# A change to a kernel

A Trainium2 kernel in Tile for eight cores. Each change is traced through the code before it is run; then its result is given, and at the end why.

## The inputs

From the reference program:

~~~python
D_MODEL = 2048
BATCH = 1
SEQ = 256
DEPTH = 1
N_HEADS = 8
HEAD_DIM = 128
N_KV_HEADS = 2
ATTN_WIDTH = N_HEADS * HEAD_DIM
KV_WIDTH = N_KV_HEADS * HEAD_DIM
IDX_HEADS = 16
IDX_DIM = 64
TOPK_MAX = 256
Q_BLOCK = 128
N_BUCKETS = 32
MAX_DISTANCE = 128
POOL_WINDOWS = (2, 4, 8, 16)
N_POOL_GROUPS = 4
POOL_WIDTH = 1024
POOL_GROUP = POOL_WIDTH // N_POOL_GROUPS
PEER_HEADS = 8
PEER_KEYS = 128
PEER_QDIM = 256
PEER_TOPK = 16
N_EXPERTS = PEER_KEYS * PEER_KEYS
PEER_CHUNK = 128
EPS = 1e-6
NEG = -1e30
SPLITS = (ATTN_WIDTH, KV_WIDTH, KV_WIDTH, IDX_HEADS * IDX_DIM, IDX_DIM, IDX_HEADS, POOL_WIDTH, D_MODEL, D_MODEL)
IN_WIDTH = sum(SPLITS)
kernel_name = 'hybrid_dsa_pool_peer_block'
_drawn_inputs = setup_float32
def setup_float32(seed: int = 0) -> dict:
    key = jax.random.key(0)
    ks = jax.random.split(key, 20)
    f32 = jnp.float32
    nrm = lambda k, shape, s: jax.random.normal(k, shape, f32) * s
    return {
        'x': nrm(ks[0], (BATCH, SEQ, D_MODEL), 1.0),
        'c': nrm(ks[1], (BATCH, D_MODEL), 1.0),
        'w_ada': nrm(ks[2], (DEPTH, D_MODEL, 6 * D_MODEL), 0.5 * D_MODEL ** -0.5),
        'b_ada': nrm(ks[3], (DEPTH, 6 * D_MODEL), 0.01),
        'g_norm1': 1.0 + nrm(ks[4], (DEPTH, D_MODEL), 0.05),
        'g_norm2': 1.0 + nrm(ks[5], (DEPTH, D_MODEL), 0.05),
        'w_in': nrm(ks[6], (DEPTH, D_MODEL, IN_WIDTH), D_MODEL ** -0.5),
        'g_q': 1.0 + nrm(ks[7], (DEPTH, HEAD_DIM), 0.05),
        'g_k': 1.0 + nrm(ks[8], (DEPTH, HEAD_DIM), 0.05),
        'rel_bias': nrm(ks[9], (N_BUCKETS, N_HEADS), 0.5),
        'pool_w': nrm(ks[10], (DEPTH, N_POOL_GROUPS, POOL_GROUP, POOL_GROUP), POOL_GROUP ** -0.5),
        'pool_scale': 1.0 + nrm(ks[11], (DEPTH, POOL_WIDTH), 0.05),
        'w_attn_br': nrm(ks[12], (DEPTH, ATTN_WIDTH, D_MODEL), ATTN_WIDTH ** -0.5),
        'w_pool_br': nrm(ks[13], (DEPTH, POOL_WIDTH, D_MODEL), POOL_WIDTH ** -0.5),
        'w_out': nrm(ks[14], (DEPTH, D_MODEL, D_MODEL), D_MODEL ** -0.5),
        'w_peer_q': nrm(ks[15], (DEPTH, D_MODEL, PEER_HEADS * PEER_QDIM), D_MODEL ** -0.5),
        'peer_keys': nrm(ks[16], (DEPTH, PEER_HEADS, 2, PEER_KEYS, PEER_QDIM // 2), (PEER_QDIM // 2) ** -0.5),
        'peer_u': nrm(ks[17], (DEPTH, N_EXPERTS, D_MODEL), D_MODEL ** -0.5),
        'peer_v': nrm(ks[18], (DEPTH, N_EXPERTS, D_MODEL), PEER_HEADS ** -0.5),
    }
def setup_float32(seed=0):
    import zlib
    import numpy as np
    out = dict(_drawn_inputs(seed))
    spreads = {}
    factors = {'b_ada': 5.24,
     'g_norm1': 4.403,
     'g_norm2': 15.885,
     'g_q': 8.0,
     'g_k': 8.0,
     'rel_bias': 3.022,
     'pool_scale': 6.214}
    for name, (base, spread) in spreads.items():
        noise = np.random.default_rng([zlib.crc32(name.encode()), seed]).standard_normal(out[name].shape)
        drawn = base * np.exp(spread * noise) if base else spread * noise
        out[name] = __import__('jax').numpy.asarray(drawn.astype(out[name].dtype))
    for name, factor in factors.items():
        out[name] = (out[name] * factor).astype(out[name].dtype)
    return out
def setup_inputs():
    return {k: jnp.asarray(v).astype(jnp.bfloat16) for k, v in setup_float32(0).items()}
~~~

## The kernel

This version passes the check below. Parts that the changes do not touch are left out, as marked.

~~~python
import math
import numpy as np
import concourse.bass as bass
from concourse import mybir
F32 = mybir.dt.float32
BF16 = mybir.dt.bfloat16
U32 = mybir.dt.uint32
ALU = mybir.AluOpType
ACTF = mybir.ActivationFunctionType
AX = mybir.AxisListType
GROUPS = [list(range(8))]
EPS = 1e-6
ZP = 272
DEPTH = 2
def input_shard_spec():
    c = ("core_a", "core_b", "hbm")
    return {
        "w_attn_br": (None, None, c),
        "w_pool_br": (None, None, c),
        "w_out": (None, None, c),
        "w_peer_q": (None, None, c),
        "peer_keys": (None, c, None, None, None),
# ... lines 23 to 27 left out
    }
def _bucket(dist):
    n = np.maximum(dist, 0)
    nf = np.maximum(n, 1).astype(np.float32)
    large = 16 + (np.log(nf / np.float32(16)) / math.log(8) * 16).astype(np.int32)
    return np.where(n < 16, n, np.minimum(large, 31))
def _tables():
    k = np.arange(512)
    onehot = (_bucket(255 - k)[None, :] == np.arange(32)[:, None]).astype(np.float32)
    q, s = np.arange(256)[:, None], np.arange(256)[None, :]
    causal = np.where(s <= q, 0.0, -1e30).astype(np.float32)
    band = np.zeros((8, 256, 256), np.float32)
    for r in range(8):
        w = (2, 4, 8, 16)[r // 2]
        for t in range(256):
            st = max(t + 1 - w, 0)
            band[r, st : t + 1, t] = np.float32(1.0) / np.float32(t + 1 - st)
            band[r, t, t] -= 1.0
    iot = np.broadcast_to(np.arange(128, dtype=np.float32)[:, None], (128, 8)).reshape(1, 1024)
    eye = np.eye(128, dtype=np.float32)
    sel = np.zeros((128, 2, 32), np.float32)
    for r in range(8):
        for t in range(2):
            sel[r * 16 + np.arange(16), t, t * 16 + np.arange(16)] = 1.0
    pair = np.eye(16, dtype=np.float32).reshape(16, 8, 2).transpose(1, 0, 2).copy()
    return onehot, causal, band, iot, np.concatenate([eye, eye[::-1], sel.reshape(128, 64)], 1), pair
def kernel(tc, ins, outs):
# ... lines 55 to 60 left out
    iot_d = nc.inline_tensor(iot_np, name="tb_iota")
    eye_d = nc.inline_tensor(eye_np, name="tb_eye")
    pair_d = nc.inline_tensor(pair_np, name="tb_pair")
    toep_d = nc.dram_tensor("toep_scratch", [1, 512], F32)
    pid = nc.sync.partition_id()
    from contextlib import ExitStack, nullcontext
    with ExitStack() as es:
        P = es.enter_context(tc.tile_pool(name="persist", bufs=1))
        W = es.enter_context(tc.tile_pool(name="work", bufs=2))
        PS = es.enter_context(tc.tile_pool(name="ps", bufs=3, space=bass.MemoryType.PSUM))
        FI = es.enter_context(tc.tile_pool(name="fi", bufs=2, space=bass.MemoryType.PSUM))
        TU = es.enter_context(tc.tile_pool(name="tu", bufs=2, space=bass.MemoryType.PSUM))
        TR = es.enter_context(tc.tile_pool(name="tr", bufs=1, space=bass.MemoryType.PSUM))
        def mmt():
            return PS.tile([128, 512], F32, name="mm", tag="mm")
        def fit():
            return FI.tile([128, 512], F32, name="fi", tag="fi")
        def p(name, shape, dt=F32):
            return P.tile(shape, dt, name=name)
        def f256(name, shape=(128, 256)):
            return W.tile(list(shape), F32, name=name, tag="f256", bufs=7)
        def g256(name, shape=(128, 256)):
            return W.tile(list(shape), F32, name=name, tag="g256", bufs=3)
        R = es.enter_context(tc.tile_pool(name="overlay", bufs=1))
        sizes = {F32: 4, BF16: 2, U32: 4}
        mid = [92672]
        def ov(off, name, shape, dt=F32, bufs=1):
            return R.tile(shape, dt, name=name, offset=off, bufs=bufs)
        def md(name, shape, dt=F32):
            n = int(np.prod(shape[1:])) * sizes[dt]
            t = ov(mid[0], name, shape, dt)
            mid[0] += -(-n // 32) * 32
            assert mid[0] <= 119296, mid[0]
            return t
        bulkq = []
        def bulk(out, in_):
            d = nc.sync.dma_start(out=out, in_=in_)
            if len(bulkq) >= DEPTH:
                tc.add_manual_dep(
                    d.ins, bulkq[-DEPTH].ins.name,
                    mybir.DependencyInfo(mybir.DependencyClass.Sync, mybir.DependencyReason.DATA),
                    reason="bounded load queue",
                )
            bulkq.append(d)
        def bulk_j(dst, src, n=2):
            m = dst.shape[1] // n
            for i in range(n):
                bulk(dst[:, i * m : i * m + m, :], src[:, i * m : i * m + m, :])
        m1_all = p("m1_all", [128, 8, 4])
        sc_all = p("sc_all", [128, 2, 256])
# ... lines 111 to 116 left out
        ) as cc:
            sems = iter(cc.sems)
            def bcast(dst, src, **kw):
                s = next(sems)
                inc = cc.remote_dma_broadcast_einops(dst, src, remote_sem=s, **kw)
                cc.wait_inc(s, inc, acquire=[dst])
            c_sb = p("c_sb", [128, 16], BF16)
            nc.sync.dma_start(out=c_sb[:], in_=ins["c"][0].rearrange("(p j) -> p j", j=16))
# ... lines 125 to 130 left out
            sel = eyes[:, 256:320].rearrange("p (t q) -> p t q", t=2)
            identb = p("identb", [128, 128], BF16)
            nc.vector.tensor_copy(identb[:], ident)
            ones = p("ones", [128, 128])
            nc.vector.memset(ones[:], 1.0)
            epsc = p("epsc", [128, 1])
            nc.vector.memset(epsc[:], EPS)
            wada = ins["w_ada"][0].rearrange("(p j) c -> p j c", j=16)
            def load_ada(m, t):
                bulk_j(t, wada[:, :, bass.ds(pid * 256 + 2048 * m, 256)])
                return t
            def ada_buf(i):
                return ov(76288 + 8192 * (i % 2), f"ada{i}", [128, 16, 256], BF16)
            prow = p("prow", [128, 128], BF16)
# ... lines 145 to 156 left out
            x_own = md("x_own", [128, 2, 256], BF16)
            nc.sync.dma_start(
                out=x_own[:], in_=ins["x"][0].rearrange("(t p) d -> p t d", p=128)[:, :, bass.ds(pid * 256, 256)]
            )
            win = ins["w_in"][0].rearrange("(j p) c -> p j c", p=128)
            wi = ov(16384, "wi", [128, 16, 208], BF16)
            bulk_j(wi[:, :, 0:128], win[:, :, bass.ds(pid * 128 + 1536, 128)])
            bulk(wi[:, :, 128:208], win[:, :, 2560:2640])
            pair = p("pair", [128, 2])
# ... lines 166 to 179 left out
            def load_u(b):
                uns[b] = W.tile([128, 2048], BF16, name="un", tag="un", bufs=4)
                bulk(uns[b][:], uview[:, b, :])
# ... lines 183 to 195 left out
            bulk_j(wo, ins["w_out"][0].rearrange("(k p) c -> p k c", p=128))
            bulk_j(wpq, ins["w_peer_q"][0].rearrange("(k p) c -> p k c", p=128))
            adas[3] = load_ada(3, ada_buf(4))
            oh = ov(64000, "oh", [32, 512])
            nc.gpsimd.dma_start(out=oh[:], in_=onehot_d[:, :])
            relb = p("relb", [32, 1], BF16)
            with nc.allow_non_contiguous_dma(reason="one column"):
                nc.gpsimd.dma_start(out=relb[:], in_=ins["rel_bias"][:, :])
            relf = p("relf", [32, 1])
            nc.vector.tensor_copy(relf[:], relb[:])
            kn = p("kn", [128, 2, 128], BF16)
            nc.gpsimd.dma_start(out=kn[:], in_=ins["peer_keys"][0, 0].rearrange("t n d -> n t d"))
            pw = p("pw", [128, 2, 128], BF16)
            nc.gpsimd.dma_start(out=pw[:], in_=ins["pool_w"][0, 0].rearrange("(t p) e -> p t e", p=128))
            cf = p("cf", [128, 16])
            nc.scalar.activation(cf[:], c_sb[:], ACTF.Silu)
# ... lines 212 to 214 left out
            pt_ps = TR.tile([128, 128], BF16, name="trp", tag="tr")
# ... lines 216 to 219 left out
            def ada_part(ms, ps):
                for m in ms:
                    for h in range(2):
                        o = (h * 6 + m) * 2
                        for j in range(16):
                            nc.tensor.matmul(
                                ps[:, o : o + 2], adas[m][:, j, h * 128 : h * 128 + 128], cs[:, j, :],
                                start=(j == 0), stop=(j == 15),
                            )
                lo, n = min(ms), len(ms)
                psv = ps[:, 0:24].rearrange("p (h m u) -> p h m u", h=2, m=6)[:, :, lo : lo + n, :]
                dst = mod[:].rearrange("p (h m) -> p h m", h=2)[:, :, lo : lo + n]
                bb = pt[:, 0:12].rearrange("p (h m) -> p h m", h=2)[:, :, lo : lo + n]
                tmp = W.tile([128, 2, n], F32, name="adat", tag="adat")
                nc.vector.tensor_tensor(tmp[:], bb, psv[:, :, :, 0], ALU.add)
                nc.vector.tensor_add(dst, tmp[:], psv[:, :, :, 1])
            ada_part([0, 1], mmt())
            m1 = p("m1", [128, 4])
            nc.vector.tensor_copy(
# ... lines 239 to 241 left out
            ps = fit()
            nc.tensor.matmul(ps[0:1, 0:512], relf[:], oh[:], start=True, stop=True)
            trow = ov(66048, "trow", [1, 512])
            nc.scalar.copy(trow[:], ps[0:1, 0:512])
            nc.scalar.dma_start(out=toep_d[:, :], in_=trow[:])
            bias = md("bias", [128, 2, 256])
            for t in range(2):
                nc.scalar.dma_start(
                    out=bias[:, t, :],
                    in_=bass.AP(tensor=toep_d, offset=128 - 128 * t, ap=[[1, 128], [1, 256]]),
                )
            junk = ov(59904, "junk", [128, 2048], BF16)
            ssx = p("ssx", [128, 2])
            for t in range(2):
                nc.scalar.activation(junk[:], x_nat[:, t, :], ACTF.Square, accum_out=ssx[:, t : t + 1])
            rst = p("rst", [128, 2])
            nc.vector.tensor_scalar(rst[:], ssx[:], 1.0 / 2048, EPS, ALU.mult, ALU.add)
            nc.scalar.activation(rst[:], rst[:], ACTF.Sqrt)
            nc.vector.reciprocal(rst[:], rst[:])
            rbp = mmt()
            for t in range(2):
                dg = W.tile([128, 128], F32, name="dg", tag="dg")
# ... lines 264 to 268 left out
            for j0 in range(0, 16, 4):
                tp = TU.tile([128, 4, 256], BF16, name="trx", tag="tu")
                for j in range(4):
                    for t in range(2):
                        nc.tensor.transpose(
                            tp[:, j, t * 128 : t * 128 + 128],
                            x_nat[:, t, (j0 + j) * 128 : (j0 + j) * 128 + 128], identb[:],
                        )
                nc.vector.tensor_tensor(
                    xh[:, j0 : j0 + 4, :], tp[:], rb[:].unsqueeze(1).to_broadcast([128, 4, 256]), ALU.mult
                )
# ... lines 280 to 305 left out
            iw_ps = TR.tile([128, 2, 2], F32, name="iwp", tag="tr")
# ... lines 307 to 326 left out
            scm = md("scm", [32, 256])
            sc_ps = mmt()
            for t in range(2):
                nc.tensor.matmul(sc_ps[0:32, 0:256], sel[:, t, :], sc_all[:, t, :], start=(t == 0), stop=(t == 1))
            nc.vector.tensor_tensor(scm[:], sc_ps[0:32, 0:256], cau[:], ALU.add)
            cur = scm
            m8 = p("m8", [32, 8, 8])
            for i in range(8):
                nc.vector.max(m8[:, i, :], cur[:])
                if i < 7:
                    nxt = W.tile([32, 256], F32, name="scw", tag="f256", bufs=7)
# ... lines 338 to 341 left out
            mkb = md("mkb", [32, 256], BF16)
            nc.vector.tensor_scalar(mkb[:], scm[:], thr[:], -1e30, ALU.is_lt, ALU.mult)
            bcast(mk_all[:], mkb[:], repeat="R (t p) s -> S (R p) t s", sizes={"p": 16})
            lastmm = [None]
            def colmajor(wt, c0, srcs):
                ps = fit()
                n = len(srcs) * 16
                i = 0
                for j in range(16):
                    for src in srcs:
                        lastmm[0] = nc.tensor.matmul(
                            ps[:, 0:256], wt[:, j, c0 : c0 + 128], src[:, j, :], start=(i == 0), stop=(i == n - 1)
                        )
                        i += 1
                return ps
            qk = []
            for i, col in ((0, 31), (1, 32)):
                with tc.issue_after(idx_last.ins):
                    ps = colmajor(wq, i * 128, (hh, hl))
                raw = md(f"qkr{i}", [128, 256])
                nc.vector.tensor_copy(raw[:], ps[:, 0:256])
                sq = g256("sq")
# ... lines 364 to 397 left out
            gate_last = []
            sg = md("sg", [128, 4, 256])
            for i in range(4):
                with tc.issue_after(v_last.ins):
                    ps = colmajor(wg, i * 128, (hh,))
                gate_last.append(lastmm[0])
                nc.scalar.activation(sg[:, i, :], ps[:, 0:256], ACTF.Sigmoid)
            oT_ps = mmt()
            pTs = md("pTs", [128, 2, 256], BF16)
            for t in range(2):
                ps = mmt()
                nc.tensor.matmul(ps[:, 0:256], flip, bias[:, t, :], start=True, stop=False)
                nc.tensor.matmul(
                    ps[:, 0:256], qnT[:, t * 128 : t * 128 + 128], knT[:], start=False, stop=True
                )
                lg = f256("lg")
                mx = W.tile([128, 1], F32, name="mx", tag="mx")
# ... lines 415 to 419 left out
                sm = W.tile([128, 1], F32, name="sm", tag="sm")
                nc.scalar.activation(pe[:], lg[:], ACTF.Exp, bias=mx[:], accum_out=sm[:])
                nc.vector.reciprocal(sm[:], sm[:])
                pb = W.tile([128, 256], BF16, name="pb", tag="pb")
                nc.vector.tensor_scalar_mul(pb[:], pe[:], sm[:])
                tp = TR.tile([128, 2, 128], BF16, name="trp2", tag="tr")
                for s_ in range(2):
                    nc.tensor.transpose(tp[:, s_, :], pb[:, s_ * 128 : s_ * 128 + 128], identb[:])
                nc.vector.tensor_copy(pTs[:, :, t * 128 : t * 128 + 128], tp[:])
            for s_ in range(2):
                nc.tensor.matmul(oT_ps[:, 0:256], v_sb[:, s_, :], pTs[:, s_, :], start=(s_ == 0), stop=(s_ == 1))
            o_snd = md("o_snd", [128, 256], BF16)
            nc.scalar.copy(o_snd[:], oT_ps[:, 0:256])
            bcast(o_all[:], o_snd[:], repeat="R p t -> S p R t")
            with tc.issue_after(gate_last[3].ins):
                ada_part([2], fit())
                ada_part([4], fit())
                ada_part([3], fit())
            a2 = p("a2", [128, 2])
            modv = mod[:].rearrange("p (h m) -> p h m", h=2)
            nc.vector.scalar_tensor_tensor(a2[:], modv[:, :, 4], 1.0, pt[:, 28:30], ALU.add, ALU.mult)
            xo = md("xo", [128, 2, 256])
            tpx = TU.tile([128, 2, 256], BF16, name="trxo", tag="tu")
            for h in range(2):
                for t in range(2):
                    nc.tensor.transpose(
                        tpx[:, h, t * 128 : t * 128 + 128], x_own[:, t, h * 128 : h * 128 + 128], identb[:]
                    )
            nc.vector.tensor_copy(xo[:], tpx[:])
            kT = p("kT", [128, 2, 128])
            tpk = TU.tile([128, 2, 128], BF16, name="trk", tag="tu")
            for i in range(2):
                nc.tensor.transpose(tpk[:, i, :], kn[:, i, :], identb[:])
            nc.vector.tensor_copy(kT[:], tpk[:])
        zh_all = ov(65536, "zh_all", [128, 2, 8, ZP], BF16)
        zl_all = ov(74240, "zl_all", [128, 2, 8, ZP], BF16)
        mg_all = ov(82944, "mg_all", [128, 8, 2, 256], BF16)
        ss_all = p("ss_all", [8, 256])
        ls_all = p("ls_all", [128, 3, 32], BF16)
        with tc.collective(
            replica_groups=GROUPS, sems=7, shared_outs=[mg_all[:], zh_all[:], zl_all[:], ss_all[:], ls_all[:]]
        ) as cc:
# ... lines 462 to 464 left out
            for dh in range(2):
                ps = mmt()
                for k in range(8):
                    nc.tensor.matmul(
                        ps[:, 0:256], wpb[:, k, dh * 128 : dh * 128 + 128], pl_all[:, k, :], start=(k == 0), stop=(k == 7)
                    )
                t1 = f256("t1m")
                nc.vector.tensor_tensor(t1[:], ps[:, 0:256], sg[:, 2 + dh, :], ALU.mult)
                t1s.append(t1)
            for dh in range(2):
                ps = mmt()
                for k in range(8):
                    y_last = nc.tensor.matmul(
                        ps[:, 0:256], wab[:, k, dh * 128 : dh * 128 + 128], o_all[:, k, :], start=(k == 0), stop=(k == 7)
                    )
                t2 = f256("t2m")
                nc.vector.tensor_tensor(t2[:], ps[:, 0:256], sg[:, dh, :], ALU.mult)
                nc.vector.tensor_add(mg[:, dh, :], t2[:], t1s[dh][:])
            bcast(mg_all[:], mg[:], repeat="R p h t -> S p R h t")
            x1 = p("x1", [128, 2, 256])
# ... lines 485 to 491 left out
            for h in range(2):
# ... lines 493 to 498 left out
                nc.vector.scalar_tensor_tensor(
                    x1[:, h, :], ps[:, 0:256], modv[:, h, 2:3], xo[:, h, :], ALU.mult, ALU.add
# ... lines 501 to 530 left out
            for i in range(2):
                ps = pps[i]
                nc.vector.tensor_tensor(pqT[:, i, :], ps[:, 0:256], r2[:], ALU.mult)
                bc = W.tile([128, 1], F32, name="bc", tag="bc")
                nc.vector.tensor_copy(bc[:], ps[:, 256:257])
                nc.vector.tensor_scalar_add(pqT[:, i, :], pqT[:, i, :], bc[:])
            iot8 = p("iot8", [128, 128, 8], BF16)
            for i in range(4):
                iot32 = g256("iot32", [128, 32, 8])
                nc.sync.dma_start(
                    out=iot32[:].rearrange("p n t -> p (n t)"),
                    in_=iot_d[:, i * 256 : i * 256 + 256].to_broadcast([128, 256]),
                )
                nc.gpsimd.tensor_copy(iot8[:, i * 32 : i * 32 + 32, :], iot32[:])
            iota16 = p("iota16", [128, 2, 16, 16], BF16)
            nc.gpsimd.tensor_copy(
                iota16[:].rearrange("p i k a -> p (i k) a"), iot8[:, 0:16, 0].unsqueeze(1).to_broadcast([128, 32, 16])
            )
            ls_snd = p("ls_snd", [16, 3, 256], BF16)
            for t in range(2):
# ... lines 551 to 558 left out
                v16 = W.tile([128, 2, 16], F32, name="v16", tag="v16")
                i16 = W.tile([128, 2, 16], U32, name="i16", tag="i16")
# ... lines 561 to 563 left out
                for i in range(2):
                    s2 = W.tile([128, 128], F32, name="sw", tag="sw")
# ... lines 566 to 579 left out
                b16 = W.tile([128, 16], F32, name="b16", tag="b16")
                p16 = W.tile([128, 16], U32, name="p16", tag="p16")
# ... lines 582 to 587 left out
                ab = W.tile([128, 2, 16], U32, name="ab", tag="ab")
                nc.vector.tensor_scalar(ab[:, 0, :], p16[:], 4, None, ALU.logical_shift_right)
                nc.vector.tensor_scalar(ab[:, 1, :], p16[:], 15, None, ALU.bitwise_and)
                abf = W.tile([128, 2, 16], F32, name="abf", tag="abf")
                nc.vector.tensor_copy(abf[:], ab[:])
                i16f = W.tile([128, 2, 16], F32, name="i16f", tag="i16f")
                nc.vector.tensor_copy(i16f[:], i16[:])
                lst = W.tile([128, 3, 16], BF16, name="lst", tag="lst")
                eq = W.tile([128, 2, 16, 16], F32, name="eq", tag="eq", bufs=1)
# ... lines 597 to 604 left out
                nb = W.tile([128, 1], F32, name="nb", tag="nb")
                nc.vector.tensor_scalar_mul(nb[:], b16[:, 0:1], -1.0)
                ge = W.tile([128, 16], F32, name="ge", tag="ge")
                gs = W.tile([128, 1], F32, name="gs", tag="gs")
# ... lines 609 to 611 left out
                tp = TR.tile([16, 3, 128], BF16, name="trl", tag="tr")
# ... lines 613 to 616 left out
        g_all = ov(119296, "g_all", [128, 8, 16, 32], BF16)
# ... lines 618 to 627 left out
        ) as cc:
            sems = iter(cc.sems)
            aT = ov(92672, "aT", [128, 16, 256], BF16)
            uT = []
            for b in range(16):
                if b >= 4:
                    load_u(b)
                ut_b = ov(4096 * b, f"uT{b}", [128, 16, 128], BF16)
                for half in range(2):
                    tp = TU.tile([128, 8, 128], BF16, name="tru", tag="tu")
                    anchor = gate_last[1] if b < 4 else y_last if b < 6 else wo_last if b < 9 else pq_last
                    with tc.issue_after(anchor.ins):
                        for k in range(8):
                            kk = half * 8 + k
                            nc.tensor.transpose(tp[:, k, :], uns[b][:, kk * 128 : kk * 128 + 128], identb[:])
                    dst = ut_b[:, half * 8 : half * 8 + 8, :]
                    if half and b < 9:
                        nc.vector.tensor_copy(dst, tp[:])
                    else:
                        nc.scalar.copy(dst, tp[:])
                uT.append(ut_b)
            uT_mm = []
            for b in range(16):
                ps = mmt()
                for h in range(2):
                    for r in range(8):
                        um = nc.tensor.matmul(
                            ps[:, 0:257], uT[b][:, r * 2 + h, :], zh_all[:, h, r, 0:257],
                            start=(h + r == 0), stop=(h * 8 + r == 15),
                        )
                uT_mm.append(um)
                ub = W.tile([128, 1], F32, name="ub", tag="ub")
                nc.vector.tensor_copy(ub[:], ps[:, 256:257])
                ut = g256("ut")
                nc.vector.tensor_tensor(ut[:], ps[:, 0:256], r2[:], ALU.mult)
                nc.scalar.activation(aT[:, b, :], ut[:], ACTF.Gelu, bias=ub[:])
            adas[5] = load_ada(5, ov(109056, "ada5l", [128, 16, 256], BF16))
            vview = ins["peer_v"][0].rearrange("(b p) d -> p b d", p=128)
            vb = {}
            order = (12, 13, 14, 15, 0, 1, 2, 3, 4, 5, 6, 7, 8, 9, 10, 11)
            for b in order:
                off = 4096 * b if b < 12 else 74240 + 4096 * (b - 12)
                vb[b] = ov(off, f"v{b}", [128, 8, 2, 128], BF16)
                bulk(vb[b][:].rearrange("p r h c -> p (r h c)"), vview[:, b, :])
            with tc.issue_after(uT_mm[7].ins):
                ada_part([5], fit())
            gt_ps = fit()
            for h in range(2):
                dg = W.tile([128, 128], F32, name="dg2", tag="dg")
                nc.vector.tensor_scalar_mul(dg[:], ident, modv[:, h, 5:6])
                nc.tensor.matmul(gt_ps[:, h * 128 : h * 128 + 128], ones[:], dg[:], start=True, stop=True)
            gtb = ov(118272, "gtb", [128, 256])
            nc.scalar.copy(gtb[:], gt_ps[:, 0:256])
            x1_ps = fit()
            for t in range(2):
                for h in range(2):
                    nc.tensor.transpose(
                        x1_ps[:, t * 256 + h * 128 : t * 256 + h * 128 + 128], x1[:, h, t * 128 : t * 128 + 128], ident
                    )
            x1t = p("x1t", [128, 2, 256])
            nc.scalar.copy(x1t[:], x1_ps[:].rearrange("p (t c) -> p t c", t=2))
# ... lines 689 to 692 left out
                def lrow(l):
                    return ls_all[:, l, t0 : t0 + 8].unsqueeze(1).to_broadcast([128, 128, 8])
# ... lines 695 to 709 left out
            for b in order:
# ... lines 711 to 714 left out
            for i, (h, t0, n) in enumerate(pieces):
                snd = ov((109056, 113152, 115200)[i], f"po_snd{i}", [128, 8, n], BF16)
                for r in range(8):
                    ps = mmt()
# ... lines 719 to 723 left out
                    if r % 2:
                        nc.vector.tensor_copy(snd[:, r, :], ps[:, 0:n])
                    else:
                        nc.scalar.copy(snd[:, r, :], ps[:, 0:n])
                bcast(po_red[i][:], snd[:], rearrange="R p S t -> S p R t")
                nt = n // 128
                o_fin = ov((117248, 117760, 118016)[i], f"o_fin{i}", [128, nt, 128], BF16)
                fps = FI.tile([128, nt, 128], F32, name="fin", tag="fi")
# ... lines 732 to 743 left out
                for t in range(nt):
                    lo = t0 + t * 128
                    nc.sync.dma_start(
# ... lines 747 to 749 left out
~~~

## The check

Each version is built for the chip and then run in the instruction-level simulator with its race detector on. The run must end, and the outputs must be finite and agree with the reference within bounds. A version can fail by a data race, a semaphore race, a deadlock, NaN or inf, wrong values, a read of memory that it has not written, or a refusal by the build. The simulator fills memory that was never written with NaN and refuses most reads of bytes that still belong to an earlier tile. Tile gives a tile its slot at its first write; tiles of one tag take their slots in the order in which the code first writes them, while other ready work may be reordered; a deadlock over slots is found when the kernel is built. The race detector takes semaphore waits and drains, with what follows from them, as order. Queue order serves between TensorE's matmuls and transposes, except in the row-tile case below; on another engine it does not order a compute instruction's write after an earlier compute instruction's read, whatever the distance. It also counts as data races, when nothing orders them, two engines on one PSUM bank and 32-partition quadrant, reads included; two matmuls from different row tiles of one tiling mode into one bank and quadrant; and two Pool instructions in which different Q7 cores both read or both write the same 16 partitions, the cores being counted from each operand's start partition. A wait on an engine's compute instruction covers its earlier compute instructions. Most reads of SBUF or PSUM bytes last written under another tensor's name are refused, padding included.

## Change 1, to the kernel above

~~~diff
--- before.py
+++ after.py
@@ -1,4 +1,5 @@
 import math
+import ml_dtypes
 import numpy as np
 import concourse.bass as bass
 from concourse import mybir
@@ -33,7 +34,7 @@
     return np.where(n < 16, n, np.minimum(large, 31))
 def _tables():
     k = np.arange(512)
-    onehot = (_bucket(255 - k)[None, :] == np.arange(32)[:, None]).astype(np.float32)
+    onehot = (_bucket(255 - k)[None, :] == np.arange(32)[:, None]).astype(ml_dtypes.bfloat16)
     q, s = np.arange(256)[:, None], np.arange(256)[None, :]
     causal = np.where(s <= q, 0.0, -1e30).astype(np.float32)
     band = np.zeros((8, 256, 256), np.float32)
@@ -43,7 +44,7 @@
             st = max(t + 1 - w, 0)
             band[r, st : t + 1, t] = np.float32(1.0) / np.float32(t + 1 - st)
             band[r, t, t] -= 1.0
-    iot = np.broadcast_to(np.arange(128, dtype=np.float32)[:, None], (128, 8)).reshape(1, 1024)
+    iot = np.broadcast_to(np.arange(128, dtype=np.float32)[:, None], (128, 8)).reshape(1, 1024).astype(ml_dtypes.bfloat16)
     eye = np.eye(128, dtype=np.float32)
     sel = np.zeros((128, 2, 32), np.float32)
     for r in range(8):
@@ -61,7 +62,7 @@
     iot_d = nc.inline_tensor(iot_np, name="tb_iota")
     eye_d = nc.inline_tensor(eye_np, name="tb_eye")
     pair_d = nc.inline_tensor(pair_np, name="tb_pair")
-    toep_d = nc.dram_tensor("toep_scratch", [1, 512], F32)
+    toep_d = nc.dram_tensor("toep_scratch", [1, 512], BF16)
     pid = nc.sync.partition_id()
     from contextlib import ExitStack, nullcontext
     with ExitStack() as es:
@@ -131,6 +132,8 @@
             sel = eyes[:, 256:320].rearrange("p (t q) -> p t q", t=2)
             identb = p("identb", [128, 128], BF16)
             nc.vector.tensor_copy(identb[:], ident)
+            flipb = p("flipb", [128, 128], BF16)
+            nc.vector.tensor_copy(flipb[:], flip)
             ones = p("ones", [128, 128])
             nc.vector.memset(ones[:], 1.0)
             epsc = p("epsc", [128, 1])
@@ -157,6 +160,14 @@
             x_own = md("x_own", [128, 2, 256], BF16)
             nc.sync.dma_start(
                 out=x_own[:], in_=ins["x"][0].rearrange("(t p) d -> p t d", p=128)[:, :, bass.ds(pid * 256, 256)]
+            )
+            iot8 = p("iot8", [128, 128, 8], BF16)
+            nc.sync.dma_start(
+                out=iot8[:].rearrange("p n t -> p (n t)"), in_=iot_d[:, :].to_broadcast([128, 1024])
+            )
+            iota16 = p("iota16", [128, 2, 16, 16], BF16)
+            nc.gpsimd.tensor_copy(
+                iota16[:].rearrange("p i k a -> p (i k) a"), iot8[:, 0:16, 0].unsqueeze(1).to_broadcast([128, 32, 16])
             )
             win = ins["w_in"][0].rearrange("(j p) c -> p j c", p=128)
             wi = ov(16384, "wi", [128, 16, 208], BF16)
@@ -196,16 +207,15 @@
             bulk_j(wo, ins["w_out"][0].rearrange("(k p) c -> p k c", p=128))
             bulk_j(wpq, ins["w_peer_q"][0].rearrange("(k p) c -> p k c", p=128))
             adas[3] = load_ada(3, ada_buf(4))
-            oh = ov(64000, "oh", [32, 512])
+            adas[5] = load_ada(5, ada_buf(5))
+            oh = p("oh", [32, 512], BF16)
             nc.gpsimd.dma_start(out=oh[:], in_=onehot_d[:, :])
             relb = p("relb", [32, 1], BF16)
             with nc.allow_non_contiguous_dma(reason="one column"):
                 nc.gpsimd.dma_start(out=relb[:], in_=ins["rel_bias"][:, :])
-            relf = p("relf", [32, 1])
-            nc.vector.tensor_copy(relf[:], relb[:])
             kn = p("kn", [128, 2, 128], BF16)
             nc.gpsimd.dma_start(out=kn[:], in_=ins["peer_keys"][0, 0].rearrange("t n d -> n t d"))
-            pw = p("pw", [128, 2, 128], BF16)
+            pw = md("pw", [128, 2, 128], BF16)
             nc.gpsimd.dma_start(out=pw[:], in_=ins["pool_w"][0, 0].rearrange("(t p) e -> p t e", p=128))
             cf = p("cf", [128, 16])
             nc.scalar.activation(cf[:], c_sb[:], ACTF.Silu)
@@ -217,12 +227,13 @@
             pt = p("pt", [128, 33])
             nc.vector.tensor_copy(pt[:], pt_ps[:, 0:33])
             mod = p("mod", [128, 12])
+            lastmm = [None]
             def ada_part(ms, ps):
                 for m in ms:
                     for h in range(2):
                         o = (h * 6 + m) * 2
                         for j in range(16):
-                            nc.tensor.matmul(
+                            lastmm[0] = nc.tensor.matmul(
                                 ps[:, o : o + 2], adas[m][:, j, h * 128 : h * 128 + 128], cs[:, j, :],
                                 start=(j == 0), stop=(j == 15),
                             )
@@ -234,26 +245,19 @@
                 nc.vector.tensor_tensor(tmp[:], bb, psv[:, :, :, 0], ALU.add)
                 nc.vector.tensor_add(dst, tmp[:], psv[:, :, :, 1])
             ada_part([0, 1], mmt())
+            ada_last = lastmm[0]
             m1 = p("m1", [128, 4])
-            nc.vector.tensor_copy(
+            m1_copy = nc.vector.tensor_copy(
                 m1[:].rearrange("p (h m) -> p h m", h=2), mod[:].rearrange("p (h m) -> p h m", h=2)[:, :, 0:2]
             )
             bcast(m1_all[:], m1[:], repeat="R p f -> S p R f")
-            ps = fit()
-            nc.tensor.matmul(ps[0:1, 0:512], relf[:], oh[:], start=True, stop=True)
-            trow = ov(66048, "trow", [1, 512])
-            nc.scalar.copy(trow[:], ps[0:1, 0:512])
-            nc.scalar.dma_start(out=toep_d[:, :], in_=trow[:])
-            bias = md("bias", [128, 2, 256])
-            for t in range(2):
-                nc.scalar.dma_start(
-                    out=bias[:, t, :],
-                    in_=bass.AP(tensor=toep_d, offset=128 - 128 * t, ap=[[1, 128], [1, 256]]),
-                )
             junk = ov(59904, "junk", [128, 2048], BF16)
             ssx = p("ssx", [128, 2])
-            for t in range(2):
-                nc.scalar.activation(junk[:], x_nat[:, t, :], ACTF.Square, accum_out=ssx[:, t : t + 1])
+            junk2 = ov(64000, "junk2", [128, 2048], BF16)
+            nc.scalar.activation(junk[:], x_nat[:, 0, :], ACTF.Square, accum_out=ssx[:, 0:1])
+            nc.vector.tensor_tensor_reduce(
+                junk2[:], x_nat[:, 1, :], x_nat[:, 1, :], 1.0, 0.0, ALU.mult, ALU.add, accum_out=ssx[:, 1:2]
+            )
             rst = p("rst", [128, 2])
             nc.vector.tensor_scalar(rst[:], ssx[:], 1.0 / 2048, EPS, ALU.mult, ALU.add)
             nc.scalar.activation(rst[:], rst[:], ACTF.Sqrt)
@@ -268,15 +272,17 @@
             xh = ov(0, "xh", [128, 16, 256])
             for j0 in range(0, 16, 4):
                 tp = TU.tile([128, 4, 256], BF16, name="trx", tag="tu")
-                for j in range(4):
-                    for t in range(2):
-                        nc.tensor.transpose(
-                            tp[:, j, t * 128 : t * 128 + 128],
-                            x_nat[:, t, (j0 + j) * 128 : (j0 + j) * 128 + 128], identb[:],
-                        )
-                nc.vector.tensor_tensor(
-                    xh[:, j0 : j0 + 4, :], tp[:], rb[:].unsqueeze(1).to_broadcast([128, 4, 256]), ALU.mult
-                )
+                with tc.issue_after(ada_last.ins) if j0 >= 8 else nullcontext():
+                    for j in range(4):
+                        for t in range(2):
+                            nc.tensor.transpose(
+                                tp[:, j, t * 128 : t * 128 + 128],
+                                x_nat[:, t, (j0 + j) * 128 : (j0 + j) * 128 + 128], identb[:],
+                            )
+                with tc.issue_after(m1_copy.ins) if j0 >= 8 else nullcontext():
+                    nc.vector.tensor_tensor(
+                        xh[:, j0 : j0 + 4, :], tp[:], rb[:].unsqueeze(1).to_broadcast([128, 4, 256]), ALU.mult
+                    )
             a1 = p("a1", [128, 16])
             mv = m1_all[:].rearrange("p r (h m) -> p (r h) m", h=2)
             sh1 = p("sh1", [128, 16])
@@ -327,7 +333,7 @@
             scm = md("scm", [32, 256])
             sc_ps = mmt()
             for t in range(2):
-                nc.tensor.matmul(sc_ps[0:32, 0:256], sel[:, t, :], sc_all[:, t, :], start=(t == 0), stop=(t == 1))
+                sel_last = nc.tensor.matmul(sc_ps[0:32, 0:256], sel[:, t, :], sc_all[:, t, :], start=(t == 0), stop=(t == 1))
             nc.vector.tensor_tensor(scm[:], sc_ps[0:32, 0:256], cau[:], ALU.add)
             cur = scm
             m8 = p("m8", [32, 8, 8])
@@ -342,7 +348,17 @@
             mkb = md("mkb", [32, 256], BF16)
             nc.vector.tensor_scalar(mkb[:], scm[:], thr[:], -1e30, ALU.is_lt, ALU.mult)
             bcast(mk_all[:], mkb[:], repeat="R (t p) s -> S (R p) t s", sizes={"p": 16})
-            lastmm = [None]
+            ps = fit()
+            nc.tensor.matmul(ps[0:1, 0:512], relb[:], oh[:], start=True, stop=True)
+            trow = W.tile([1, 512], BF16, name="trow", tag="eq", bufs=1)
+            nc.scalar.copy(trow[:], ps[0:1, 0:512])
+            nc.scalar.dma_start(out=toep_d[:, :], in_=trow[:])
+            bias = md("bias", [128, 2, 256], BF16)
+            for t in range(2):
+                nc.scalar.dma_start(
+                    out=bias[:, t, :],
+                    in_=bass.AP(tensor=toep_d, offset=128 - 128 * t, ap=[[1, 128], [1, 256]]),
+                )
             def colmajor(wt, c0, srcs):
                 ps = fit()
                 n = len(srcs) * 16
@@ -356,7 +372,7 @@
                 return ps
             qk = []
             for i, col in ((0, 31), (1, 32)):
-                with tc.issue_after(idx_last.ins):
+                with tc.issue_after((sel_last if i else idx_last).ins):
                     ps = colmajor(wq, i * 128, (hh, hl))
                 raw = md(f"qkr{i}", [128, 256])
                 nc.vector.tensor_copy(raw[:], ps[:, 0:256])
@@ -395,18 +411,21 @@
             po_snd = md("pool_snd", [128, 256], BF16)
             nc.vector.tensor_scalar_mul(po_snd[:], ps[:, 0:256], pt[:, 30:31])
             bcast(pl_all[:], po_snd[:], repeat="R p t -> S p R t")
+            with tc.issue_after(v_last.ins):
+                ada_part([2], fit())
+                ada_part([4], fit())
             gate_last = []
             sg = md("sg", [128, 4, 256])
             for i in range(4):
                 with tc.issue_after(v_last.ins):
                     ps = colmajor(wg, i * 128, (hh,))
                 gate_last.append(lastmm[0])
-                nc.scalar.activation(sg[:, i, :], ps[:, 0:256], ACTF.Sigmoid)
+                nc.scalar.activation(sg[:, i, :], ps[:, 0:256], ACTF.Tanh, scale=0.5)
             oT_ps = mmt()
             pTs = md("pTs", [128, 2, 256], BF16)
             for t in range(2):
                 ps = mmt()
-                nc.tensor.matmul(ps[:, 0:256], flip, bias[:, t, :], start=True, stop=False)
+                nc.tensor.matmul(ps[:, 0:256], flipb[:], bias[:, t, :], start=True, stop=False)
                 nc.tensor.matmul(
                     ps[:, 0:256], qnT[:, t * 128 : t * 128 + 128], knT[:], start=False, stop=True
                 )
@@ -427,29 +446,32 @@
                     nc.tensor.transpose(tp[:, s_, :], pb[:, s_ * 128 : s_ * 128 + 128], identb[:])
                 nc.vector.tensor_copy(pTs[:, :, t * 128 : t * 128 + 128], tp[:])
             for s_ in range(2):
-                nc.tensor.matmul(oT_ps[:, 0:256], v_sb[:, s_, :], pTs[:, s_, :], start=(s_ == 0), stop=(s_ == 1))
+                oT_last = nc.tensor.matmul(oT_ps[:, 0:256], v_sb[:, s_, :], pTs[:, s_, :], start=(s_ == 0), stop=(s_ == 1))
             o_snd = md("o_snd", [128, 256], BF16)
             nc.scalar.copy(o_snd[:], oT_ps[:, 0:256])
             bcast(o_all[:], o_snd[:], repeat="R p t -> S p R t")
             with tc.issue_after(gate_last[3].ins):
-                ada_part([2], fit())
-                ada_part([4], fit())
                 ada_part([3], fit())
+                ada_part([5], fit())
             a2 = p("a2", [128, 2])
             modv = mod[:].rearrange("p (h m) -> p h m", h=2)
             nc.vector.scalar_tensor_tensor(a2[:], modv[:, :, 4], 1.0, pt[:, 28:30], ALU.add, ALU.mult)
+            gth = p("gth", [128, 2])
+            nc.vector.tensor_scalar_mul(gth[:], modv[:, :, 2], 0.5)
             xo = md("xo", [128, 2, 256])
             tpx = TU.tile([128, 2, 256], BF16, name="trxo", tag="tu")
-            for h in range(2):
-                for t in range(2):
-                    nc.tensor.transpose(
-                        tpx[:, h, t * 128 : t * 128 + 128], x_own[:, t, h * 128 : h * 128 + 128], identb[:]
-                    )
+            with tc.issue_after(idx_last.ins):
+                for h in range(2):
+                    for t in range(2):
+                        nc.tensor.transpose(
+                            tpx[:, h, t * 128 : t * 128 + 128], x_own[:, t, h * 128 : h * 128 + 128], identb[:]
+                        )
             nc.vector.tensor_copy(xo[:], tpx[:])
             kT = p("kT", [128, 2, 128])
             tpk = TU.tile([128, 2, 128], BF16, name="trk", tag="tu")
-            for i in range(2):
-                nc.tensor.transpose(tpk[:, i, :], kn[:, i, :], identb[:])
+            with tc.issue_after(idx_last.ins):
+                for i in range(2):
+                    nc.tensor.transpose(tpk[:, i, :], kn[:, i, :], identb[:])
             nc.vector.tensor_copy(kT[:], tpk[:])
         zh_all = ov(65536, "zh_all", [128, 2, 8, ZP], BF16)
         zl_all = ov(74240, "zl_all", [128, 2, 8, ZP], BF16)
@@ -469,7 +491,7 @@
                         ps[:, 0:256], wpb[:, k, dh * 128 : dh * 128 + 128], pl_all[:, k, :], start=(k == 0), stop=(k == 7)
                     )
                 t1 = f256("t1m")
-                nc.vector.tensor_tensor(t1[:], ps[:, 0:256], sg[:, 2 + dh, :], ALU.mult)
+                nc.vector.scalar_tensor_tensor(t1[:], sg[:, 2 + dh, :], 1.0, ps[:, 0:256], ALU.add, ALU.mult)
                 t1s.append(t1)
             for dh in range(2):
                 ps = mmt()
@@ -478,7 +500,7 @@
                         ps[:, 0:256], wab[:, k, dh * 128 : dh * 128 + 128], o_all[:, k, :], start=(k == 0), stop=(k == 7)
                     )
                 t2 = f256("t2m")
-                nc.vector.tensor_tensor(t2[:], ps[:, 0:256], sg[:, dh, :], ALU.mult)
+                nc.vector.scalar_tensor_tensor(t2[:], sg[:, dh, :], 1.0, ps[:, 0:256], ALU.add, ALU.mult)
                 nc.vector.tensor_add(mg[:, dh, :], t2[:], t1s[dh][:])
             bcast(mg_all[:], mg[:], repeat="R p h t -> S p R h t")
             x1 = p("x1", [128, 2, 256])
@@ -497,7 +519,7 @@
                         start=(k == 0), stop=(k == 15),
                     )
                 nc.vector.scalar_tensor_tensor(
-                    x1[:, h, :], ps[:, 0:256], modv[:, h, 2:3], xo[:, h, :], ALU.mult, ALU.add
+                    x1[:, h, :], ps[:, 0:256], gth[:, h : h + 1], xo[:, h, :], ALU.mult, ALU.add
                 )
                 nc.scalar.activation(zh[:, h, 0:256], x1[:, h, :], ACTF.Copy, scale=a2[:, h : h + 1])
                 bcast(zh_all[:, h], zh[:, h, :], repeat="R p t -> S p R t")
@@ -534,18 +556,6 @@
                 bc = W.tile([128, 1], F32, name="bc", tag="bc")
                 nc.vector.tensor_copy(bc[:], ps[:, 256:257])
                 nc.vector.tensor_scalar_add(pqT[:, i, :], pqT[:, i, :], bc[:])
-            iot8 = p("iot8", [128, 128, 8], BF16)
-            for i in range(4):
-                iot32 = g256("iot32", [128, 32, 8])
-                nc.sync.dma_start(
-                    out=iot32[:].rearrange("p n t -> p (n t)"),
-                    in_=iot_d[:, i * 256 : i * 256 + 256].to_broadcast([128, 256]),
-                )
-                nc.gpsimd.tensor_copy(iot8[:, i * 32 : i * 32 + 32, :], iot32[:])
-            iota16 = p("iota16", [128, 2, 16, 16], BF16)
-            nc.gpsimd.tensor_copy(
-                iota16[:].rearrange("p i k a -> p (i k) a"), iot8[:, 0:16, 0].unsqueeze(1).to_broadcast([128, 32, 16])
-            )
             ls_snd = p("ls_snd", [16, 3, 256], BF16)
             for t in range(2):
                 ps = mmt()
@@ -627,6 +637,27 @@
             replica_groups=GROUPS, sems=7, shared_outs=[g_all[:]] + [t[:] for t in po_red] + [t[:] for t in out_all]
         ) as cc:
             sems = iter(cc.sems)
+            g_snd = ov(100864, "g_snd", [128, 8, 16, 32], BF16)
+            for t0 in range(0, 32, 8):
+                A1 = ov(109056, "A1", [128, 128, 8], BF16, bufs=2)
+                A2 = ov(113152, "A2", [128, 128, 8], BF16, bufs=2)
+                def lrow(l):
+                    return ls_all[:, l, t0 : t0 + 8].unsqueeze(1).to_broadcast([128, 128, 8])
+                nc.vector.tensor_tensor(A2[:], iot8[:], lrow(1), ALU.is_equal)
+                nc.vector.tensor_tensor(A1[:], iot8[:], lrow(0), ALU.is_equal)
+                nc.vector.tensor_tensor(A1[:], A1[:], lrow(2), ALU.mult)
+                for u in range(2):
+                    ps = fit()
+                    for t in range(4):
+                        nc.tensor.matmul(
+                            ps[:, t * 128 : t * 128 + 128], A2[:, :, u * 4 + t], A1[:, :, u * 4 + t],
+                            start=True, stop=True,
+                        )
+                    nc.scalar.copy(
+                        g_snd[:].rearrange("p s i t -> p (s i) t")[:, :, t0 + u * 4 : t0 + u * 4 + 4],
+                        ps[:].rearrange("p (t n) -> p n t", t=4),
+                    )
+            bcast(g_all[:], g_snd[:], rearrange="R p S i t -> S p R i t")
             aT = ov(92672, "aT", [128, 16, 256], BF16)
             uT = []
             for b in range(16):
@@ -635,13 +666,13 @@
                 ut_b = ov(4096 * b, f"uT{b}", [128, 16, 128], BF16)
                 for half in range(2):
                     tp = TU.tile([128, 8, 128], BF16, name="tru", tag="tu")
-                    anchor = gate_last[1] if b < 4 else y_last if b < 6 else wo_last if b < 9 else pq_last
+                    anchor = oT_last if b < 2 else y_last if b < 4 else wo_last if b < 8 else pq_last
                     with tc.issue_after(anchor.ins):
                         for k in range(8):
                             kk = half * 8 + k
                             nc.tensor.transpose(tp[:, k, :], uns[b][:, kk * 128 : kk * 128 + 128], identb[:])
                     dst = ut_b[:, half * 8 : half * 8 + 8, :]
-                    if half and b < 9:
+                    if half and b < 8:
                         nc.vector.tensor_copy(dst, tp[:])
                     else:
                         nc.scalar.copy(dst, tp[:])
@@ -661,7 +692,6 @@
                 ut = g256("ut")
                 nc.vector.tensor_tensor(ut[:], ps[:, 0:256], r2[:], ALU.mult)
                 nc.scalar.activation(aT[:, b, :], ut[:], ACTF.Gelu, bias=ub[:])
-            adas[5] = load_ada(5, ov(109056, "ada5l", [128, 16, 256], BF16))
             vview = ins["peer_v"][0].rearrange("(b p) d -> p b d", p=128)
             vb = {}
             order = (12, 13, 14, 15, 0, 1, 2, 3, 4, 5, 6, 7, 8, 9, 10, 11)
@@ -669,8 +699,6 @@
                 off = 4096 * b if b < 12 else 74240 + 4096 * (b - 12)
                 vb[b] = ov(off, f"v{b}", [128, 8, 2, 128], BF16)
                 bulk(vb[b][:].rearrange("p r h c -> p (r h c)"), vview[:, b, :])
-            with tc.issue_after(uT_mm[7].ins):
-                ada_part([5], fit())
             gt_ps = fit()
             for h in range(2):
                 dg = W.tile([128, 128], F32, name="dg2", tag="dg")
@@ -686,32 +714,12 @@
                     )
             x1t = p("x1t", [128, 2, 256])
             nc.scalar.copy(x1t[:], x1_ps[:].rearrange("p (t c) -> p t c", t=2))
-            g_snd = ov(100864, "g_snd", [128, 8, 16, 32], BF16)
-            for t0 in range(0, 32, 8):
-                A1 = ov(109056, "A1", [128, 128, 8], BF16, bufs=2)
-                A2 = ov(113152, "A2", [128, 128, 8], BF16, bufs=2)
-                def lrow(l):
-                    return ls_all[:, l, t0 : t0 + 8].unsqueeze(1).to_broadcast([128, 128, 8])
-                nc.vector.tensor_tensor(A2[:], iot8[:], lrow(1), ALU.is_equal)
-                nc.vector.tensor_tensor(A1[:], iot8[:], lrow(0), ALU.is_equal)
-                nc.vector.tensor_tensor(A1[:], A1[:], lrow(2), ALU.mult)
-                for u in range(2):
-                    ps = fit()
-                    for t in range(4):
-                        nc.tensor.matmul(
-                            ps[:, t * 128 : t * 128 + 128], A2[:, :, u * 4 + t], A1[:, :, u * 4 + t],
-                            start=True, stop=True,
-                        )
-                    nc.scalar.copy(
-                        g_snd[:].rearrange("p s i t -> p (s i) t")[:, :, t0 + u * 4 : t0 + u * 4 + 4],
-                        ps[:].rearrange("p (t n) -> p n t", t=4),
-                    )
-            bcast(g_all[:], g_snd[:], rearrange="R p S i t -> S p R i t")
             for b in order:
                 nc.vector.tensor_mul(
                     aT[:, b, :].rearrange("p (r t) -> p r t", r=8), aT[:, b, :].rearrange("p (r t) -> p r t", r=8),
                     g_all[:, :, b, :],
                 )
+            held = []
             for i, (h, t0, n) in enumerate(pieces):
                 snd = ov((109056, 113152, 115200)[i], f"po_snd{i}", [128, 8, n], BF16)
                 for r in range(8):
@@ -722,7 +730,7 @@
                                 ps[:, 0:n], vb[b][:, r, h, :], aT[:, b, t0 : t0 + n], start=(q == 0), stop=(q == 15)
                             )
                     if r % 2:
-                        nc.vector.tensor_copy(snd[:, r, :], ps[:, 0:n])
+                        evac = nc.vector.tensor_copy(snd[:, r, :], ps[:, 0:n])
                     else:
                         nc.scalar.copy(snd[:, r, :], ps[:, 0:n])
                 bcast(po_red[i][:], snd[:], rearrange="R p S t -> S p R t")
@@ -741,9 +749,18 @@
                         o_fin[:, t, :], tmp[:], x1t[:, t0 // 128 + t, h * 128 : h * 128 + 128]
                     )
                 bcast(out_all[i][:], o_fin[:], repeat="R p t c -> S p t R c")
+                for d in held:
+                    tc.add_manual_dep(
+                        d.ins, evac.ins.name,
+                        mybir.DependencyInfo(mybir.DependencyClass.Sync, mybir.DependencyReason.DATA),
+                        reason="after the last exchange has started",
+                    )
+                held = []
                 for t in range(nt):
                     lo = t0 + t * 128
-                    nc.sync.dma_start(
+                    d = nc.sync.dma_start(
                         out=out[0][lo : lo + 128, :].rearrange("p (r h c) -> p r h c", r=8, h=2)[:, :, h, :],
                         in_=out_all[i][:, t, :, :],
                     )
+                    if i == 1:
+                        held.append(d)
~~~

### Trace

1. Inventory, in diff order.
 - Tables: `onehot` and `iot` become bfloat16; `toep_d` becomes BF16 [1,512].
 - New `flipb` [128,128] BF16 in `persist`.
 - `iot8` is loaded by one DMA near `x_own`, with `iota16` after it; the `iot32` loop is removed.
 - `adas[5]` goes to `ada_buf(5)`; `ada5l` is removed. `oh` moves to `persist` as BF16, `relf` is dropped, `pw` moves to `md`.
 - `lastmm` moves up; `ada_last` and `m1_copy` are new anchors for `trx` with j0 >= 8.
 - The Toeplitz block moves below the `mk_all` exchange; `trow` takes tag `eq`; `bias` becomes BF16.
 - `ssx` column 1 is made on Vector through `junk2` at 64000.
 - `sel_last` and `oT_last` become anchors, and `idx_last` now anchors `trxo` and `trk` too; `ada_part` [2],[4] precede the gates, [3],[5] follow them.
 - Sigmoid becomes Tanh with `gth`.
 - The `g_snd` block moves before `aT`; `uT` anchors and copy engines change.
 - `held` delays the output DMA of piece 1.

2. Do the bfloat16 tables lose values? `onehot` holds 0 and 1. `iot` holds 0 to 127, within bfloat16's 8 significant bits. `relb` is already BF16, so each product in `nc.tensor.matmul(ps[0:1, 0:512], relb[:], oh[:]...)` selects one BF16 value, and the copy into BF16 `trow` is exact. `flipb` is a 0/1 matrix, so flipping `bias` into fp32 PSUM is exact too. Both operands of that matmul are now BF16. The following `qnT`/`knT` matmul adds with `start=False` to the same fp32 columns. Values unchanged.

3. Toeplitz indices: the offset counts elements. t=0 reads 128 to 128+127+255=510, and t=1 reads 0 to 382. Both lie within 512, all written by `trow`. `trow` is 1024 bytes in a slot sized for `eq` (2·16·16·4 = 2048). Its reader is the DMA into `toep_d`, and `eq` is first written much later, in the second collective. With bufs=1 the first `eq` waits for that DMA, which waits for nothing in the list code. No cycle.

4. `iot8`: one DMA writes 1024 elements per partition, from [1,1024] broadcast to [128,1024]; dtypes match, so the SP queue performs no cast. `iota16` reads `iot8[:, 0:16, 0]`, written by that DMA. Both Pool operands start at partition 0, so each core keeps its own 16 partitions. The removed loop's `iot32` tiles were in tag `g256`, whose other tiles no longer wait for them.

5. Does `junk2` overlap live bytes? It spans 64000 to 68096, next to `junk` (59904 to 64000). That is exactly the old `oh` (2048) plus `trow` (2048) space, and both left. `zh_all` at 65536 comes in the second collective and waits for release. The location of `x_nat` is left out, but it was live across the loading of the old `oh`. The two inputs of `tensor_tensor_reduce` are the same view, so they start in one quadrant, the condition the Trainium skill's VectorE page asks for. `accum_out` is F32. `ssx` columns 0 and 1 have different writers, and `rst` reads both through tracked dependencies. The positional order (scale, scalar, op0, op1) is not shown by any printed line; it stays a residual.

6. Space: `persist` gains 256 (`flipb`), 1024 (`oh`) and a small `gth`, and loses `pw` at 512 and `relf`: about 768 bytes net. The `md` sum gains 512 and loses 1024 from `bias`, so the assert at 119296 is easier. The total cannot be formed, since `po_red`, `out_all` and other tiles are left out.

7. Can `adas[5]` be loaded without a cycle? `ada_buf(5)` is 76288+8192 = 84480 to 92672. `adas[3]` is at 76288. The lines placing `adas[2]` and `adas[4]` are left out, but whichever earlier tile lies at 84480, all its readers are in [0,1], [2] or [4], which now precede the gates. `ada_part([5])` comes after them in code. Bulk order is `wo`, `wpq`, `adas[3]`, `adas[5]`; [3] and [5] run after `gate_last[3]`, so even a `wpq` load that waits for gate weights can finish first. The next printed bulk after that is `load_u(4)`, which nothing before `ada_part([5])` needs.

8. FI has two slots. First writes include, in this order, Toeplitz, the colmajor tiles, ada2, ada4, four gates, ada3, ada5. Each tile is drained by Vector or ScalarE without needing a later FI tile. The middle trip: gate0 takes ada2's slot after `adat` adds read it. Later, the eight `g_snd` tiles, then `gt_ps`, `x1_ps` and `fin`, follow the same pattern. PSUM stays at 3+2+2+1 = 8 banks.

9. Remote overlap: `mg_all` is 82944 to 91136, over `ada5`. Could a peer write it while `ada_part([5])` still reads? `mg_all` is named in `shared_outs` of the second collective, opened after that reader. Old `ada4` (76288 to 84480) overlapped both `mg_all` and `zl_all` through the same declaration, so no new kind of handoff is needed.

10. Anchors: `trx` j0=8 waits for `ada_last`, whose matmuls need `adas[0]`, `adas[1]` and `cs`, not `xh`. `m1_copy` reads `mod`, produced from those matmuls and `pt`. The DVE edge for j0=8 therefore points to work independent of `xh`. `sel_last` needs `sc_all`, produced by index work before it; the second wq matmul feeds nothing there. `trxo` and `trk` follow the four `trx` tiles in tag `tu`, and `idx_last` needs neither of them. `tru` for b=0 waits for `oT_last`, earlier in code. Nothing closes a loop.

11. Gate arithmetic: sigmoid(z) = (1+tanh(z/2))/2. `(sg + 1.0) * ps` gives twice the gated product for both branches, so `mg` is doubled, and `gth` = 0.5·`modv[:, :, 2]` halves it at `x1`. Doubling is exact in BF16. `scalar_tensor_tensor` has one PSUM tensor input, legal by the Trainium skill's PSUM page. `gth` is written after `ada_part([2])` and indexed `h : h + 1`, matching `modv[:, h, 2:3]`.

12. Moved `g_snd`: 100864+8192 = 109056; `A1` two slots of 2048 reach 113152; `A2` reaches 117248. `aT` ends at 100864. All disjoint; they wait for `md` releases from earlier collectives. `ls_all` and `iot8` are written before. `ada5l` at 109056 is gone. Does the move change which semaphore `g_all` uses? It was the first `bcast` of this collective and still is; 1+3+3 = 7 matches `sems=7`. `po_snd` comes after `A1`/`A2`.

13. `dst` for b=8 moves to ScalarE; the TU order is unchanged, and `uT` slots still wait on the overlaid weights' readers. b=8 and its anchor `pq_last` agree.

14. `held`: i=0 leaves it empty; i=1 appends its output DMA; i=2 adds an edge from that DMA to `evac`, now the r=7 copy of piece 2. The edge points to an instruction later in code. Can `evac` need the DMA? `evac` needs `ps` and `po_snd2` at 115200; the DMA only reads `out_all[1]`, its own tile. No printed line of piece 2 before `evac` uses SP or `out_all[1]`. Scheduling is done on leaving the context, so the edge can be honoured.

15. Weighing: no printed line yields a race, a cycle or a wrong value. The riskiest new access is `adas[5]` over 84480 to 92672, closed by `ada_part([4])` being issued before the gates and `shared_outs=[mg_all[:], ...` after `ada_part([5])`. Residual doubt lies with the reduce's signature, the backward `held` edge and the unsummed space. The forecast is a pass.

Verdict before the run: it passes the check (chance of passing: 77 in 100).

### Result

The version passed the check.

## Why change 1 passed

A near version deadlocked:

~~~text
concourse.bass_interp.DeadlockException: Deadlock detected!
Tile oh_215 (needed by I-216, InstDMACopy from kernel.py::210) is waiting for a slot of tag 'offset=119296 bytes=2048 bufs=1 align_bytes=32' of pool 'overlay' (bufs=1); live tiles on the bytes of that tag's free slots: wab_199.
Tile ada4_209 (needed by I-210, InstDMACopy from kernel.py::98) is waiting for a slot of tag 'offset=76288 bytes=8192 bufs=1 align_bytes=32' of pool 'overlay' (bufs=1); all of that tag's slots are held by ada2_193.
If the tiles on a line above must be live at the same time, raise bufs= for their tag or give some of them another tag.
[cut]
~~~

From that version to this one (the hunks that bear on the fault; 4 others are left out):

~~~diff
--- before.py
+++ after.py
@@ -207,14 +209,12 @@
             adas[3] = load_ada(3, ada_buf(4))
             adas[5] = load_ada(5, ada_buf(5))
-            oh = ov(119296, "oh", [32, 512])
+            oh = p("oh", [32, 512], BF16)
             nc.gpsimd.dma_start(out=oh[:], in_=onehot_d[:, :])
             relb = p("relb", [32, 1], BF16)
             with nc.allow_non_contiguous_dma(reason="one column"):
                 nc.gpsimd.dma_start(out=relb[:], in_=ins["rel_bias"][:, :])
-            relf = p("relf", [32, 1])
-            nc.vector.tensor_copy(relf[:], relb[:])
             kn = p("kn", [128, 2, 128], BF16)
             nc.gpsimd.dma_start(out=kn[:], in_=ins["peer_keys"][0, 0].rearrange("t n d -> n t d"))
-            pw = p("pw", [128, 2, 128], BF16)
+            pw = md("pw", [128, 2, 128], BF16)
             nc.gpsimd.dma_start(out=pw[:], in_=ins["pool_w"][0, 0].rearrange("(t p) e -> p t e", p=128))
             cf = p("cf", [128, 16])
@@ -350,9 +350,9 @@
             bcast(mk_all[:], mkb[:], repeat="R (t p) s -> S (R p) t s", sizes={"p": 16})
             ps = fit()
-            nc.tensor.matmul(ps[0:1, 0:512], relf[:], oh[:], start=True, stop=True)
-            trow = ov(121344, "trow", [1, 512])
+            nc.tensor.matmul(ps[0:1, 0:512], relb[:], oh[:], start=True, stop=True)
+            trow = W.tile([1, 512], BF16, name="trow", tag="eq", bufs=1)
             nc.scalar.copy(trow[:], ps[0:1, 0:512])
             nc.scalar.dma_start(out=toep_d[:, :], in_=trow[:])
-            bias = md("bias", [128, 2, 256])
+            bias = md("bias", [128, 2, 256], BF16)
             for t in range(2):
                 nc.scalar.dma_start(
~~~

The easiest place to break was the Toeplitz block, now placed after the `mk_all` exchange: its inputs must not wait for bytes whose release depends on its result. `oh = p("oh", [32, 512], BF16)` keeps that right. It has its own bytes in `persist`, so its load waits for no other tile.

The near version wrote `oh = ov(119296, "oh", [32, 512])`. The message says `oh_215` waits on bytes held by `wab_199`. `wab` is read by the `y_last` matmuls beside `o_all[:, k, :]`. `o_all` needs the attention, whose logits start from `bias`, which is read back from `toep_d`, filled from `trow`, computed from `oh`. So `oh` waits for `wab`, and `wab` for `oh`.

The line on `ada4_209` and `ada2_193` likely follows: the Toeplitz `fit()` comes before the later FI tiles in code, so `ada_part([2], fit())` cannot free its buffer, if `ada2` is that part's tile, whose load line is left out. The message shows that a tile waits for bytes on which an earlier tile is still live; that a tile stays live until its last access is Tile's release rule, which the message does not spell out.

In the kernel before the change `oh` lay at 64000 and was consumed early. The near version also had `trow` on overlay bytes, at 121344, and the repair moves it too. In tag `eq` it is safe: the first `eq` waits only for the DMA into `toep_d`.

On a chip. No chip run of this version is shown, and a pass in the simulator leaves that open.

The trace in hindsight. The forecast was right. The recounted sums hold, among them offsets up to 510 and 382, `A2` ending at 117248, and about 768 net bytes in `persist`. Steps 3, 7 and 8 decided most: they closed `trow`, the `adas[5]` load and the FI order. No step asked what `oh` itself waits for; step 6 only counted its bytes, so the risk that the near version met was passed over. Step 5 on `x_nat`, step 7 on the placement of the earlier `ada` tiles, and step 10 on `idx_last` and `sel_last` rested on left-out lines. The pass settles the doubts about the reduce's signature, the `held` edge and space, for the build and the simulator only.

To carry over. When a table's consumer moves later and its tile is placed on overlay bytes, follow the last reader of the tile already on those bytes, and check that this reader does not need the table's own result.
